# A change to a kernel

A Trainium2 kernel in raw Bass. Each change is traced through the code before it is run; then its result is given, and at the end why.

## The inputs

From the reference program:

~~~python
D_MODEL = 1024
BATCH = 1
SEQ = 256
DEPTH = 2
HEAD_DIM = 64
BLOCK = 128
LRU_WIDTH = D_MODEL // 2
LRU_BLOCKS = 8
LRU_BLOCK = LRU_WIDTH // LRU_BLOCKS
CONV_WIDTH = 4
LRU_C = 8.0
FOX_HEADS = (D_MODEL // 2) // HEAD_DIM
DIL_HEADS = (D_MODEL // 2) // HEAD_DIM
DIL_PATTERN = ((128, 1), (512, 4), (2048, 16))
SWA_Q_HEADS = (D_MODEL // 2) // HEAD_DIM
SWA_KV_HEADS = 2
SWA_WINDOW = 128
MEM_LEN = 256
XA_HEADS = 4
XA_HEAD_DIM = D_MODEL // XA_HEADS
D_FF = 4 * D_MODEL
ROPE_THETA = 10000.0
EPS = 1e-6
N_EVEN = (DEPTH + 1) // 2
N_ODD = DEPTH // 2
FOX_W = FOX_HEADS * HEAD_DIM
DIL_W = DIL_HEADS * HEAD_DIM
SWA_QW = SWA_Q_HEADS * HEAD_DIM
SWA_KW = SWA_KV_HEADS * HEAD_DIM
AB_IN = 2 * LRU_WIDTH + 3 * FOX_W + FOX_HEADS
AB_MIX = LRU_WIDTH + FOX_W
CD_IN = 3 * DIL_W + SWA_QW + 2 * SWA_KW
CD_MIX = DIL_W + SWA_QW
DEPTH_2 = 1
GRID_W = 64
N_Q_HEADS = 8
N_KV_HEADS = 2
ATTN_WIDTH = N_Q_HEADS * HEAD_DIM
KV_WIDTH = N_KV_HEADS * HEAD_DIM
Q_BLOCK = 128
DN_HEADS = 8
def setup_inputs(seed=0):
    out = dict(first_inputs(seed))
    for name, value in second_inputs(seed + 1).items():
        if name != "x":
            out[name + "_2"] = value
    return out
def setup_inputs(seed=0):
    import zlib
    import numpy as np
    out = dict(_drawn_inputs(seed))
    spreads = {}
    factors = {'lru_b_a': 8.0,
     'lru_b_i': 3.425,
     'cd_sink': 8.0,
     'xa_norm': 3.073,
     'b_ada_2': 5.005,
     'norm1_w_2': 3.358,
     'q_norm_w_2': 8.0,
     'k_norm_w_2': 8.0,
     'dn_norm_w_2': 7.719,
     'norm2_w_2': 3.332}
    for name, (base, spread) in spreads.items():
        noise = np.random.default_rng([zlib.crc32(name.encode()), seed]).standard_normal(out[name].shape)
        drawn = base * np.exp(spread * noise) if base else spread * noise
        out[name] = __import__('jax').numpy.asarray(drawn.astype(out[name].dtype))
    for name, factor in factors.items():
        out[name] = (out[name] * factor).astype(out[name].dtype)
    return out
~~~

## The kernel

This version passes the check below. Parts that the changes do not touch are left out, as marked.

~~~python
import itertools
import math
from contextlib import ExitStack
import numpy as np
import concourse.bass as bass
from concourse import mybir
F32 = mybir.dt.float32
ALU = mybir.AluOpType
ACT = mybir.ActivationFunctionType
AX = mybir.AxisListType
P = 128
S = 256
D = 1024
DC = D // P
TT = S // P
# ... lines 16 to 18 left out
NE = 16
CAP = 2 * S // NE
EG = P // CAP
NG = NE // EG
# ... lines 23 to 25 left out
UNIT = DC * 512
NB = 32
COLS = {}
NCOL = 0
# ... lines 30 to 38 left out
NCON = 0
for _name, _n in (("ones", P), ("eps", 1), ("ident", P), ("cum", 2 * P), ("slot", CAP), ("ehd", DC * 16), ("pile", NB),
# ... lines 41 to 44 left out
def constants():
# ... lines 46 to 53 left out
    put("pile", i[:, None] % NB == np.arange(NB)[None, :])
# ... lines 55 to 88 left out
    put("slot", np.broadcast_to(np.arange(1, CAP + 1), (P, CAP)))
# ... lines 90 to 93 left out
def dense_units(a):
# ... lines 95 to 104 left out
    matrix(a["ab_w_in"], 2560)
# ... lines 106 to 122 left out
    for c0 in (1280, 768, 1792, 0):
        unit(a["w_in_2"], 0, D, c0, 512)
    unit(a["w_kv_2"], 0, D, 0, 384)
    unit(a["w_in_2"], 0, D, 2304, 512)
    gates_at = len(units)
    unit(a["w_in_2"], 0, D, 2848, 512)
    unit(a["w_in_2"], 0, D, 3360, 512)
    for c0 in (3872, 4384):
        unit(a["w_in_2"], 0, D, c0, 512)
# ... lines 132 to 135 left out
def program(nc, a, out, plan):
    ctx = ExitStack()
    with ctx:
        def sb(name, n):
            return ctx.enter_context(nc.sbuf_tensor(name, [P, n], F32))
        def sem(name):
            return ctx.enter_context(nc.semaphore(name))
        ring = sb("ring", SLOTS * UNIT)
        xTt, hTt, side = sb("xT", DC * S), sb("hT", DC * S), sb("side", 2080)
        cols, cons, small_w = sb("cols", NCOL), sb("cons", NCON), sb("small_w", 64 + 256 + 128)
        arena, lru_w_, rtp = sb("arena", 13104), sb("lru_w", 1024), sb("root_pairs", 1024)
        more, rt, rs, sml = sb("more", 1280), sb("root", S), sb("rstd", S), sb("sml", 856)
        extra = sb("extra", UNIT)
        pb = ctx.enter_context(nc.psum_tensor("pb", [P, 8, 512], F32))
        def view(t, at, *shape):
            v = t[:, at:at + math.prod(shape)]
            if len(shape) == 2:
                return v.rearrange("p (a b) -> p a b", a=shape[0])
            if len(shape) == 3:
                return v.rearrange("p (a b c) -> p a b c", a=shape[0], b=shape[1])
            return v
        def col(name, i=0, n=1):
            at = COLS[name][0] + i
            return cols[:, at:at + n]
        def con(name, *shape):
            return view(cons, CONS[name][0], *(shape or (CONS[name][1],)))
        ident, ones, eps = con("ident"), con("ones"), con("eps")
        cum, neg = con("cum", 2, P), con("neg", 2, P)
        ehd = con("ehd", DC, 16)
        LATE, DEAD, LAST = CONS["rot1"][0], CONS["rot2"][0], NCON - UNIT // 2
        w_f, w_ba, w_rt = view(small_w, 0, DC, 8), view(small_w, 64, DC, 32), view(small_w, 320, DC, NE)
        xT, hT, memT = view(xTt, 0, DC, S), view(hTt, 0, DC, S), view(side, 0, DC, S)
        qT, kT, vt, yT = (view(arena, 2048 * i, *((2, 1024) if i == 2 else (DC, S))) for i in range(4))
        pr2, pr, pT = view(arena, 8192, 4, 2, S), view(arena, 9216, 2, 2, S), view(arena, 10240, 2, 512)
        sq, epsm = view(arena, 8192, DC, S), view(more, 1152, P)
        raw_x = view(arena, 6144, DC, S)
        up, uc = view(side, 0, 4, 259), view(side, 1040, 4, S)
        gt = view(arena, 6144, 4, S)
        lru_w = view(lru_w_, 0, 8, P)
        l_r, l_i, l_a = view(side, 0, 4, S), view(arena, 8192, 4, S), view(arena, 9216, 4, S)
        l_g = view(lru_w_, 0, 4, S)
        fz = [arena[0:8, 1024 + S * i:1024 + S * (i + 1)] for i in range(4)]
        fy = [arena[0:8, 3072 + S * i:3072 + S * (i + 1)] for i in range(4)]
        cc = view(arena, 3072 + 3 * S, S)
        zr, ra, rb = view(arena, 6144, 14, S), view(arena, 9728, 2, S), view(arena, 10240, 2, S)
        hid, hrelu = view(arena, 0, FC, S), view(more, 0, 2, 512)
        c_row = view(arena, 9216, D)
        us1, us2, us4 = view(arena, 11264, 4, S), view(arena, 10240, 4, S), view(arena, 8192, 4, S)
        ut = [view(arena, 12288, 4, P), view(lru_w_, 0, 4, P), view(lru_w_, 512, 4, P), view(rtp, 0, 4, P)]
        uz = [more[:, S * i:S * (i + 1)] for i in range(4)]
        wsum = [view(arena, 10240, 4, S), view(arena, 11264, 4, S), view(arena, 12288, 3, S)]
        hsum = [view(hTt, 512 * i, 4, P) for i in range(4)]
        vw = [view(arena, 6144, 4, S), view(arena, 7168, 4, S), view(arena, 10240, 4, S)]
        mw = [view(arena, 10752, 4, S), view(arena, 11776, 4, S), view(lru_w_, 0, 4, S)]
        mh = [view(more, 0, 4, P), view(more, 512, 4, P), view(rtp, 0, 4, P), view(rtp, 512, 4, P)]
        vh = [view(arena, 11264 + 512 * i, 4, P) for i in range(3)] + [view(more, 0, 4, P)]
        quarters = [more[:, S * i:S * (i + 1)] for i in range(4)]
        cv, cp = view(arena, 0, 12, S), view(arena, 8192, 12, 260)
        dz = view(arena, 6144, 4, S)
        tA, tB = view(arena, 7168, 4, S), view(arena, 8192, 4, S)
        cth, dzt = view(arena, 5120, 4, S), view(more, 0, 4, S)
        gq, gk, gv = view(side, 0, 4, S), view(arena, 3072, 2, S), view(arena, 3584, 2, P)
        ra2, rb2 = view(arena, 4096, 2, S), view(arena, 4608, 2, S)
        gaT, d_o = view(side, 1024, 4, S), view(side, 0, 4, S)
        ktok, vtok = view(arena, 9216, 2, 512), view(arena, 10240, 2, 512)
        sqk, gsq, gksq = view(arena, 7168, DC, S), view(lru_w_, 0, 4, S), view(rtp, 0, 2, S)
        s_A, s_L, s_R, s_tmp = arena[:, 7168:8192], arena[:, 8192:9216], arena[:, 11312:12336], arena[:, 3840:4096]
        s_RT = s_A
        Tc, T64 = view(arena, 12336, 16, NB), view(arena, 5120, 16, 2 * NB)
        Xc, X6c = view(rtp, 0, 16, NB), view(lru_w_, 0, 16, 2 * NB)
        d_qg, d_kg = view(cons, LATE, 8, P), view(cons, LATE + 1024, 8, P)
        d_kd, d_S = view(arena, 4096, 2, 8, HD), view(arena, 11312, 2, 8, HD)
        d_vf, d_vs, d_v2 = view(more, 0, 2, 8, HD), view(arena, 7168, 2, 8, HD), view(arena, 8192, 2, 8, HD)
        osq = view(arena, 8192, 4, S)
        dnT = view(arena, 3072, 4, S)
        h2t, xe = (lru_w_, rtp), (view(hTt, 0, 4, P), view(hTt, 512, 4, P))
        rw = [more[0:NE, S * i:S * (i + 1)] for i in range(4)]
        Ph, Pq = view(arena, 10240, 2, 512), view(side, 768, 2 * P)
        tg, hg = view(side, 0, S), view(side, 256, S)
        hgT, yq, PGq = view(side, 512, 2, P), view(side, 1024, S), view(side, 1280, S)
# ... lines 216 to 224 left out
        beta, gl, gct, ekd = small(2, NE), small(2, NE), small(2, NE), small(2, NE)
        sp_a = [small(2, NE) for _ in range(4)]
        alog = small(NE)
        betaF, betaS = small(2, 4, 2), small(2, 4, 2)
        aff, selc, selm, raff = small(2, NE), small(2, NE), small(2, NE), small(2)
        top8, warm, eps2, gg, spare = small(8), small(1), small(1), small(8), small(4)
        dk_shift, g16, warms = small(4), small(16), small(6)
        raw_n1 = view(side, 0, DC, 260)[:, :, 0:S + 1]
        shifts_rt, sh_rows, logits, root_tok, rstd_tok = small(NE), small(NE), small(2, NE), small(2), small(2)
# ... lines 234 to 245 left out
        def slot_at(i):
            return (ring, i * UNIT) if i < SLOTS else {SLOTS: (arena, 4096), SLOTS + 1: (arena, 0), XSLOT: (extra, 0)}[i]
# ... lines 248 to 250 left out
        def halves_at(i):
            if i == SLOTS + 2:
                return (arena, 8192), (cons, LAST)
            t, at = slot_at(i)
            return (t, at), (t, at + UNIT // 2)
        def slot_ap(u):
# ... lines 257 to 259 left out
            if u == NDENSE + TWICE:
                return [t[:, at + i:at + i + 256] for t, at, n in QUARTERS for i in range(0, n, 256)]
            if u >= NDENSE:
                return [t[:, at:at + UNIT // 2] for t, at in halves_at(slot_of[u])]
            t, at = slot_at(slot_of[u])
            return t[:, at:at + (nr // P) * ncol].rearrange("p (c n) -> p c n", n=ncol)
        ESLOT = [XSLOT, ASLOT, TSLOT, SLOTS, R1, SLOTS + 1, LSLOT, R0, GSLOT, SLOTS + 2]
        ONCE = len(ESLOT)
        TWICE = ONCE + 1
        QUARTERS = ((arena, 11264, 1792), (more, 1024, 256), (rt, 0, 256), (small_w, 64, 256), (side, 1536, 512), (hTt, 1024, 1024))
        PIECES = (cons, DEAD, 1024), (xTt, 0, 2048), (more, 0, 1024)
        for e in range(NE):
            for j in range(NU):
                i = NU * e + j
                units.append((a["w_experts"][i], D, 512))
                slot_of.append(SLOTS + 3 if i == ONCE else SLOTS + 5 if i == TWICE else ESLOT[(i - (i > ONCE) - (i > TWICE)) % len(ESLOT)])
        nth = [slot_of[:u + 1].count(slot_of[u]) for u in range(len(units))]
        sga, sgd = view(ring, GSLOT * UNIT, DC, S), view(ring, GSLOT * UNIT + DC * S, DC, S)
        loaded = [sem(f"slot_loaded{i}") for i in range(SLOTS + 6)]
        halves_in, sums_begun = sem("halves_loaded"), sem("sums_begun")
# ... lines 280 to 344 left out
        TOK = (slice(0, P), slice(P, S))
# ... lines 346 to 357 left out
        def block_of(layer, which):
            rows_ = kT if which == "k" else qT
            at_ = 4 * (which != "q0")
            return [rows_[:, at_ + 2 * f:at_ + 2 * f + 2, TOK[t]] for t in range(TT) for f in range(2)]
        ROTATED = [qT[:, 0:2, :], qT[:, 2:4, :], kT[:, 0:2, :], kT[:, 2:4, :], qT[:, 4:6, :], qT[:, 6:8, :], kT[:, 4:6, :]]
        def mixer_block(which):
            at_ = 4 if which == "kc" else 8
            return [zr[:, at_ + 2 * f:at_ + 2 * f + 2, TOK[t]] for t in range(TT) for f in range(2)]
        def hid_count(layer, i):
            return 30 * layer + 2 + 4 * i
        def wide_sum(k):
            return wsum[2][:, k, :] if k < 3 else rs[:, :]
# ... lines 370 to 374 left out
        pr3 = view(arena, 4096, 2, 2, S)
# ... lines 376 to 384 left out
        def copied(eng, *names):
            for name in names:
                b, _, use = fillings[name]
                eng.wait_ge(freed[b], use)
# ... lines 389 to 398 left out
        def _(pe):
            at, bank, hs = [0], [0], [0]
            def fill(name, b=None):
                if b is None:
                    b = bank[0]
                    bank[0] = (b + 1) % 4
                if taken[b]:
                    pe.wait_ge(freed[b], taken[b])
                taken[b] += 1
                fillings[name] = (b, None, taken[b])
                return pb[:, b, :]
            def mark(ins, name, complete=True, u=None):
                b, _, use = fillings[name]
                marks[b] += 1
                ins.then_inc(filled[b], 1)
                if complete:
                    fillings[name] = (b, marks[b], use)
                if u is not None:
                    unit_read[u] = (b, marks[b])
# ... lines 418 to 462 left out
            def rows(tag, lhs, w, u, c0, n):
                for t in range(TT):
# ... lines 465 to 468 left out
                    mark(last, f"{tag}{t}", u=u if t == TT - 1 else None)
            def twice(tag, w, middle=None):
                for g in range(2):
# ... lines 472 to 474 left out
                    for k in range(DC):
                        last = mm(ps[:, 0:S], w[:, k, g * P:(g + 1) * P], hT[:, k, :], k == 0, k == DC - 1)
# ... lines 477 to 676 left out
            def quad(q):
                return slice(CAP * q, CAP * q + CAP)
# ... lines 679 to 734 left out
            def begin_sums(quarters):
                for q in quarters:
                    for c in range(2):
                        last = nc.tensor.matmul(pb[:, 4 + q, c * S:(c + 1) * S], ident, xT[:, 2 * q + c, :], start=c == 0, stop=False,
                                                skip_group_check=True)
                return last
# ... lines 741 to 799 left out
            def cross_columns(layer, which, banks, middle=None):
# ... lines 801 to 810 left out
                for x in "1567423":
# ... lines 812 to 823 left out
                    for f in range(2):
                        for k in range(4):
# ... lines 826 to 828 left out
                            last = nc.tensor.matmul(ps[b][:, o:o + P], lhs[x][:, k, f * P:(f + 1) * P], rhs[x][:, k, :],
                                                    start=x in "156" and f == 0 and k == 0, stop=x not in "15" and k == 3,
                                                    skip_group_check=True)
# ... lines 832 to 881 left out
            def up_columns(layer, i, ready):
# ... lines 883 to 892 left out
                for x in "1567423":
# ... lines 894 to 905 left out
                    for f in range(2):
                        for k in range(4):
# ... lines 908 to 910 left out
                            last = nc.tensor.matmul(ps[b][:, o:o + P], lhs[x][:, k, f * P:(f + 1) * P], rhs[x][:, k, :],
                                                    start=x in "156" and f == 0 and k == 0, stop=x not in "15" and k == 3,
                                                    skip_group_check=True)
                    mark(last, name, True, u if x == "3" else None)
                    product_done["up", layer, i, x] = (banks[b], marks[banks[b]])
            def mlp(layer):
# ... lines 917 to 922 left out
                for i in range(8):
# ... lines 924 to 936 left out
                    for n in order:
# ... lines 938 to 944 left out
                        for k in range(4):
                            last = nc.tensor.matmul(pq[j[0]][:, FEAT[j[1]]], rows_[l](k), cols_[r](k),
                                                    start=g == 0 and k == 0 and n < 4, stop=g == 3 and k == 3,
                                                    skip_group_check=True)
# ... lines 949 to 961 left out
            def mixer_columns(which, banks, middle=None):
# ... lines 963 to 971 left out
                for x in "1567423":
# ... lines 973 to 984 left out
                    for f in range(2):
                        for k in range(4):
# ... lines 987 to 989 left out
                            last = nc.tensor.matmul(ps[b][:, o:o + P], lhs[x][:, k, f * P:(f + 1) * P], rhs[x][:, k, :],
                                                    start=x in "156" and f == 0 and k == 0, stop=x not in "15" and k == 3,
                                                    skip_group_check=True)
# ... lines 993 to 1104 left out
            def head_sums(tag, chunks, b=None):
                ps = fill(f"{tag}_sum", b)
                for c, sq_, count in sorted(chunks, key=lambda x: x[0] % 2):
                    r, j = divmod(c, 2)
                    pe.wait_ge(l2_sq, count)
                    last = nc.tensor.matmul(ps[quad(r), 0:S], ehd[:, j:j + 2, :].rearrange("p a b -> p (a b)"), sq_,
                                            start=j == 0, stop=j == 1, skip_group_check=True)
                mark(last, f"{tag}_sum")
            def head_spread(tag, order, inverse, count, banks):
                pe.wait_ge(inv_ready, count)
                ps = [fill(f"{tag}{r}", b) for r, b in zip(order, banks)]
                for j in range(2):
                    for i in range(2):
                        for n, r in enumerate(order):
                            pick = 32 * r + 2 * j + i
                            last = mm(ps[n][half(i), j * S:(j + 1) * S], ident[quad(r), pick:pick + 1].broadcast_to([32, HD]),
                                      inverse[quad(r), :], True, True)
                            if j == i == 1:
                                mark(last, f"{tag}{r}")
            def decay_rows(p, banks):
                ps = [fill(f"gr{2 * p + e}", banks[e]) for e in range(2)]
                for d in range(2):
                    for e in range(2):
                        pick = HD * e + 8 * d + 2 * p + e
                        rows_ = slice(HD * e, HD * e + NE)
                        last = mm(ps[e][:, 2 * d * P:2 * (d + 1) * P], ident[rows_, pick:pick + 1].broadcast_to([NE, P]),
# ... lines 1131 to 1133 left out
            def triangles(p, banks):
                ps = [fill(f"kk{2 * p + e}", banks[e]) for e in range(2)]
                for t in range(TT):
# ... lines 1137 to 1151 left out
            head_spread("l2", (2, 3, 0, 1), rs, 1, (None, None, 4, 5))
# ... lines 1153 to 1161 left out
            rows("av", hT, w, u, 2 * P, P)
# ... lines 1163 to 1170 left out
            for r in range(3):
                copied(pe, f"qn{r}")
                ps = fill(f"rotg{r}", 5 + r)
                mark(mm(ps, con("rot2"), PAIRS[r], True, True), f"rotg{r}")
# ... lines 1175 to 1186 left out
            def one(b, rows_, at, n, l, r):
                return mm(pb[rows_, b, at:at + n], l, r, True, True)
# ... lines 1189 to 1248 left out
            copied(pe, *(f"tok{i}{t}" for i in range(2) for t in range(TT)))
# ... lines 1250 to 1263 left out
            def attention_up(b, parts):
                ps = fill("au0", 7) if b == 0 and parts[0] == 0 else fill(f"au{b}") if b else pb[:, 7, :]
# ... lines 1266 to 1289 left out
            for b in range(2):
                ps = [fill(f"do{e}{b}", (0, 6)[e] + b) for e in range(2)]
                for c in (2 * b, 2 * b + 1):
                    for t in range(TT):
# ... lines 1294 to 1305 left out
            last = mm(ps[:, 0:NE], ones, sh_rows, True, True)
            mark(last, "shifts_rt")
            for b in (1, 2, 3):
# ... lines 1309 to 1311 left out
                if b == 2:
                    head_spread("on", range(2), rs, 3, (5, 6))
# ... lines 1314 to 1316 left out
                ps = fill(f"du{b}")
                for j in range(2):
                    for k in range(4):
                        last = mm(ps[:, j * S:(j + 1) * S], w[:, k, (2 * b + j) * P:(2 * b + j + 1) * P], dnT[:, k, :], k == 0, k == 3)
                mark(last, f"du{b}", u=u if b == 3 else None)
            columns("wo0_", sga, ready=lambda k: pe.wait_ge(mg_ready, k // 2 + 1))
# ... lines 1323 to 1338 stand in the diff
            ps = fill("wo1_0")
            for j in range(2):
                for k in range(DC):
                    last = mm(ps[:, j * S:(j + 1) * S], w[:, k, j * P:(j + 1) * P], sga[:, k, :], k == 0, k == DC - 1)
            mark(last, "wo1_0")
            route(range(0, 4))
            w = half_unit(u, 1).rearrange("p (k n) -> p k n", n=S)
            for j in range(2):
                ps = fill(f"wo1_{1 + j}")
                for k in range(DC):
                    last = mm(ps[:, 0:S], w[:, k, j * P:(j + 1) * P], sga[:, k, :], k == 0, k == DC - 1)
                mark(last, f"wo1_{1 + j}", u=u if j == 1 else None)
# ... lines 1351 to 1363 stand in the diff
                    last = nc.tensor.transpose(ps[:, c * P:(c + 1) * P], hT[:, 4 * i + c, t * P:(t + 1) * P], ident)
                mark(last, f"h2_{t}{i}")
            turn_row(0, 0)
            turn_row(1, 0)
            turn_row(0, 1)
            pe.wait_ge(aff_ready, 1)
            ps = fill("affT")
            for t in range(TT):
                last = nc.tensor.transpose(ps[0:NE, t * P:(t + 1) * P], aff[:, t, :], ident)
            mark(last, "affT")
            turn_row(1, 1)
            for q in range(4):
# ... lines 1376 to 1389 stand in the diff
                pe.wait_ge(P_ready, 1 if g == 0 else 2)
                for c in range(4):
                    if g == i == 0 and c == 2:
                        mark(last, "xe00")
                        ps = fill("xe00_second", 1)
                    for t in range(TT):
# ... lines 1396 to 1399 left out
            for e in range(NE):
                gate_up(e, (lambda: gather(0, 1, 2)) if e == 0 else None)
                if e % EG == EG - 1 and e < NE - 1:
# ... lines 1403 to 1408 left out
        def full(eng, name):
            b, m, _ = fillings[name]
            eng.wait_ge(filled[b], m)
            return pb[:, b, :], freed[b]
# ... lines 1413 to 1417 left out
        def _(sp):
# ... lines 1419 to 1449 left out
            for u in order:
# ... lines 1451 to 1471 left out
                if u == NDENSE + ESLOT.index(SLOTS):
                    sp.wait_ge(dn_ready, 2)
                    load_quarters(QUARTERS[:4], 0)
# ... lines 1475 to 1487 left out
                if u == NDENSE + ESLOT.index(SLOTS + 2):
                    full(sp, "router")
                if u == NDENSE + TWICE:
                    continue
                if u == NDENSE + ONCE:
                    full(sp, "h2_11")
                    load_quarters(QUARTERS[4:], sum(n for _, _, n in QUARTERS[:4]))
                    sp.wait_ge(sums_begun, 1)
                    sp.dma_start(xTt[:, 0:2048], w[:, 1024:3072]).then_inc(loaded[SLOTS + 3], 16)
                    full(sp, "selT")
                    sp.dma_start(more[:, 0:1024], w[:, 3072:4096]).then_inc(loaded[SLOTS + 3], 16)
                    continue
                if u == NDENSE + ESLOT.index(SLOTS + 2):
                    sp.dma_start(arena[:, 8192:8192 + UNIT // 2], w[:, 0:UNIT // 2]).then_inc(loaded[SLOTS + 2], 16)
# ... lines 1502 to 1524 left out
                if before in (up_unit[0, 0], up_unit[1, 0]):
                    full(sp, "norm_mlp0" if before == up_unit[0, 0] else "norm_mlp1")
                    sp.dma_start(c_row, c_d.rearrange("p k -> (p k)").unsqueeze(0).broadcast_to([P, D])).then_inc(c_row_in, 16)
                if u == GATES_AT:
                    store_blocks()
            for i in range(2):
                sp.wait_ge(fin_dve, i + 1)
                sp.wait_ge(fin_act, i + 1)
                sp.dma_start(out.rearrange("(c p) t -> p c t", p=P)[:, 4 * i:4 * i + 4, :], hT[:, 4 * i:4 * i + 4, :]).then_inc(out_sent, 16)
            sp.wait_ge(out_sent, 32)
        @block.gpsimd
        def _(pool):
# ... lines 1537 to 1569 left out
            for d in range(2):
                ins = nc.gpsimd.tensor_tensor(d_kd[:, d, :, :], ktok[:, d, :].rearrange("p (h x) -> p h x", h=8),
                                              ekd[:, d, 8 * d:8 * d + 8].unsqueeze(2).broadcast_to([P, 8, HD]), ALU.mult)
# ... lines 1573 to 1576 left out
        def _(act):
# ... lines 1578 to 1584 left out
            def copy(name, dst, src=lambda ps: ps, scale=1.0):
                ps, free = full(act, name)
                fn(dst, src(ps), ACT.Copy, scale=scale).then_inc(free, 1)
# ... lines 1588 to 1600 left out
            def root(tag):
                ps, free = full(act, f"norm_{tag}")
                fn(rt[:, :], ps[:, 0:S], ACT.Sqrt, scale=1.0 / D, bias=eps).then_inc(free, 1)
# ... lines 1604 to 1606 left out
            def shift(at):
                for c in range(DC):
                    shifted[0] += 1
                    act.wait_ge(hs_ready, shifted[0])
                    fn(hT[:, c, :], hT[:, c, :], ACT.Identity, bias=modc[:, at + c:at + c + 1]).then_inc(h_ready, 1)
# ... lines 1612 to 1684 left out
            act.dma_start(small_w[:, :], a["small_w"]).then_inc(small_w_in, 16)
# ... lines 1686 to 1717 left out
            def mem_squares(i):
                if i in (1, 2):
                    act.wait_ge(mem_in, 16)
                    c = 4 * i - 4
                    fn(hT[:, c:c + 4, :], memT[:, c:c + 4, :], ACT.Square).then_inc(norm_sq, 4)
# ... lines 1723 to 1725 left out
            def first_block(layer, which):
                b, m = product_done["cross", layer, which, "1"]
                act.wait_ge(filled[b], m)
                fn(block_of(layer, which)[1], pairs(pb[:, b, :])[:, 0, :].rearrange("p (f t) -> p f t", f=2), ACT.Copy).then_inc(q1_copied, 1)
            def last_block(layer, which):
                b, _, use = fillings[f"x{which}{layer}_0"]
                act.wait_ge(out_ready, blocks_out_of(layer, which, 2))
                fn(block_of(layer, which)[0], pairs(pb[:, b, :])[:, 0, :].rearrange("p (f t) -> p f t", f=2), ACT.Copy).then_inc(freed[b], 1)
            def cross(layer, added):
# ... lines 1735 to 1737 left out
                for j in range(2):
                    copy(f"xk{layer}_0_{j}", kT[:, 2 * j:2 * j + 2, :], pairs)
# ... lines 1740 to 1742 left out
                for i in range(2):
                    b, m = product_done["value", layer, i, 0]
                    act.wait_ge(filled[b], m)
                    fn(vt[:, 0, 512 * i:512 * i + S], pb[:, b, 0:S], ACT.Copy).then_inc(vp_ready, 1)
# ... lines 1747 to 1750 left out
            def up_squares(layer, i):
# ... lines 1752 to 1764 left out
                def square(z, f, t):
                    fn(hid[:, 4 * i + 2 * f:4 * i + 2 * f + 2, TOK[t]], pairs(z), ACT.Square).then_inc(hid_ready, 1)
                product("1")
                act.wait_ge(hid_ready, hid_count(layer, i - 1))
                fn(uz[0], pb[:, fills[0][0], FEAT[0]], ACT.Copy).then_inc(p1_copied, 1)
# ... lines 1770 to 1773 left out
                relu(uz[3], pb[:, fills[0][0], FEAT[0]], 0)
# ... lines 1775 to 1780 left out
            def mlp(layer):
# ... lines 1782 to 1788 left out
                for i in range(2):
# ... lines 1790 to 1793 left out
                    ps = pb[:, b, :]
# ... lines 1795 to 1806 left out
            def first_of_mixer(which, scale):
                b, m = product_done["mixer", which, "1"]
                act.wait_ge(filled[b], m)
                fn(mixer_block(which)[1], pb[:, b, FEAT[0]].rearrange("p (f t) -> p f t", f=2), ACT.Copy, scale=scale).then_inc(m1_copied, 1)
            def last_of_mixer(which, scale):
                b, _, use = fillings[f"cd_{which}0"]
                act.wait_ge(mout_ready, 2 * (MIXER.index(which) // 2) + 2)
                fn(mixer_block(which)[0], pb[:, b, FEAT[0]].rearrange("p (f t) -> p f t", f=2), ACT.Copy, scale=scale).then_inc(freed[b], 1)
# ... lines 1815 to 1828 left out
            fn(vt[:, 0, FEAT[0]], pb[:, b, FEAT[0]], ACT.Copy).then_inc(mv_copied, 1)
            first_of_mixer("qd", 0.125)
            last_of_mixer("qd", 0.125)
            for g in range(2):
                copy(f"cd_kd{g}", zr[:, 12 + g, :], lambda ps: ps[:, 0:S])
            def copy_values():
                for t in range(TT):
                    copy(f"cd_vd{t}", vt[:, t, 512:640], lambda ps: ps[:, 0:P])
# ... lines 1837 to 1840 left out
            fn(rt[:, :], ps[:, 0:S], ACT.Sqrt, scale=1.0 / D, bias=eps2).then_inc(free, 1)
# ... lines 1842 to 1854 left out
            copy("ba_parts", rt[:, :], lambda ps: ps[:, 0:S])
            ps, _ = full(act, "ba")
            fn(beta, ps[:, 0:64].rearrange("p (t n) -> p t n", t=2)[:, :, 0:NE], ACT.Tanh, scale=0.5).then_inc(ba_th, 1)
# ... lines 1858 to 1865 left out
            fn(alog, col("a_log", 0, NE), ACT.Exp).then_inc(sp_exp, 1)
            silu_tanh(0)
            for i in range(2):
                copy(f"dq{i}", cp[:, 2 * i:2 * i + 2, 2:2 + S], pairs)
# ... lines 1870 to 1872 left out
            copy("dv0", cp[:, 8:10, 2:2 + S], pairs)
            ps, free = full(act, "gcrow")
            for e in range(2):
                rows_ = slice(HD * e, HD * e + NE)
# ... lines 1877 to 1882 left out
            head_root("l2", rt, 4, 0.25, 0)
            copy("dv1", cp[:, 10:12, 2:2 + S], pairs)
# ... lines 1885 to 1895 left out
            copy("aq0", gq[:, 0:2, :], pairs)
            decay(6)
            decay(7)
            copy("aq1", gq[:, 2:4, :], pairs)
# ... lines 1900 to 1902 left out
            for g in range(2):
                copy(f"ak{g}", gk[:, g, :], lambda ps: ps[:, 0:S])
# ... lines 1905 to 1909 left out
            for t in range(TT):
                copy(f"av{t}", gv[:, t, :], lambda ps: ps[:, 0:P])
# ... lines 1912 to 1921 left out
            for g in (0, 1):
                copy(f"X5_{g}", Xc[rows_of(g ^ 1), :, :], lambda ps: block_cols(ps[rows_of(g ^ 1), :]))
            for t in range(TT):
                copy(f"tok0{t}", ktok[:, t, :])
            for t in range(TT):
                copy(f"tok1{t}", vtok[:, t, :], scale=0.5)
            act.wait_ge(t64_zero, 1)
            copy("T5_1", T64[rows_of(1), :, 0:NB], lambda ps: block_cols(ps[rows_of(1), :]), -1.0)
            for g in (0, 1):
                copy(f"TT5_{g}", d_TT[rows_of(g ^ 1), 1 - g % 2, :, rows_of(g)], lambda ps: block_cols(ps[rows_of(g ^ 1), :]), -1.0)
            for e in range(2):
                copy(f"X6_{e}0", X6c[HD:P, 8 * e:8 * e + 8, :], lambda ps: ps[HD:P, :].rearrange("p (n x) -> p n x", n=8))
            for e in range(2):
                copy(f"TT6_{e}0", d_TT[0:HD, 0, 8 * e:8 * e + 8, HD:P],
# ... lines 1936 to 1938 left out
            for e in range(2):
                copy(f"st{e}", d_S[half(e), e, :, :], lambda ps: ps[half(e), :].rearrange("p (n x) -> p n x", n=8))
            for b in range(2):
                for e in range(2):
                    copy(f"do{e}{b}", d_o[half(e), 2 * b:2 * b + 2, :], lambda ps: pairs(ps[half(e), :]))
            for r in range(2):
                copied(act, f"do0{r}", f"do1{r}")
                head_squares(osq[:, 2 * r:2 * r + 2, :], d_o[:, 2 * r:2 * r + 2, :])
            head_root("on", rt, 2, 1.0 / HD, 2)
            for c in range(DC):
                if c == 6:
# ... lines 1950 to 1955 stand in the diff
            act.wait_ge(rt_mx, 1)
            for t in range(TT):
                ins = fn(aff[:, t, :], logits[:, t, :], ACT.Exp, bias=nmx[:, 0, t:t + 1],
                         accum_out=raff[:, t:t + 1])
            ins.then_inc(rt_e, 1)
            for t, i in ((0, 0), (1, 0), (0, 1), (1, 1)):
                copy(f"h2_{t}{i}", h2t[t][:, 512 * i:512 * (i + 1)], scale=rstd_tok[:, t:t + 1])
# ... lines 1963 to 1971 left out
            copy("gt2_rows", rs[:, :], lambda ps: ps[:, 0:S])
            gathered(0, 0)
            for e in range(NE):
                ps, _ = full(act, f"gu{e}")
                fn(tg, ps[:, 0:S], ACT.Tanh, scale=0.5).then_inc(eth_ready, 1)
                if e % EG == EG - 1 and e < NE - 1:
                    gathered(1 + e // EG, 0)
                    gathered(1 + e // EG, 1)
                copy(f"pg{e}", PGq, lambda ps: ps[:, 0:S])
                copy(f"ht{e}", hgT, lambda ps: ps[:, 0:S].rearrange("p (c n) -> p c n", c=2))
            for i in (1, 3):
                ps, _ = full(act, f"sum{i}")
                fn(hT[:, 2 * i:2 * i + 2, :], pairs(ps), ACT.Copy).then_inc(fin_act, 1)
        @block.vector
        def _(dve):
# ... lines 1987 to 1992 left out
            def invert(tag):
                copied(dve, f"norm_{tag}")
                link(V.reciprocal(rs[:, :], rt[:, :]))
            def by_rstd(n):
                return rs[:, :].unsqueeze(1).broadcast_to([P, n, S])
            def norm(tag, gain, dst=None, signal=None):
                invert(tag)
                for c in range(DC):
                    V.scalar_tensor_tensor((hT if dst is None else dst)[:, c, :], xT[:, c, :], gain(c), rs[:, :],
                                           ALU.mult, ALU.mult).then_inc(h_ready if signal is None else signal, 1)
            def shifted_norm(tag, gain):
                invert(tag)
                for c in range(DC):
                    V.scalar_tensor_tensor(hT[:, c, :], xT[:, c, :], gain[:, c:c + 1], rs[:, :], ALU.mult, ALU.mult
# ... lines 2007 to 2033 left out
            def paired(items, more_=None):
                for item in items:
                    stage, p = item
                    for e in range(2):
                        n = first(item) + e
                        ps, free = full(dve, f"s{n}")
                        for qb in range(2):
                            nk = P if qb == 0 else S
                            start = col("sink", 2 * p + e) if stage == "swa" else NEG
                            ins = V.tensor_tensor_reduce(
                                out=pr2[:, n % 4, qb, 0:nk], in0=ps[:, qb * S:qb * S + nk],
                                in1=con(CAUSAL[stage], 2, S)[:, qb, 0:nk],
# ... lines 2046 to 2164 left out
            def sum_memory():
# ... lines 2166 to 2168 left out
                V.tensor_tensor(hT[:, 0, :], hT[:, 0, :], hT[:, 1, :], ALU.add).then_inc(sum_ready, 1)
            paired(FOX, sum_memory)
            invert("mem")
            for c in range(DC):
                V.scalar_tensor_tensor(raw(c), memT[:, c, :], col("mem_norm0", c), rs[:, :], ALU.mult, ALU.mult).then_inc(mn_ready, 1)
# ... lines 2174 to 2635 left out
            for c in range(DC):
                V.scalar_tensor_tensor(hT[:, c, :], xT[:, c, :], gg[:, c:c + 1], rs[:, :], ALU.mult, ALU.mult).then_inc(hs_ready, 1)
# ... lines 2638 to 2640 left out
            for f in range(4):
                ps, _ = full(dve, f"dk{f}")
                V.tensor_copy(dk_shift[:, f:f + 1], ps[:, S:S + 1])
                V.tensor_tensor(cp[:, 4 + f, 2:2 + S], ps[:, 0:S], rs[:, :], ALU.mult).then_inc(dk_scaled, 1)
# ... lines 2645 to 2732 left out
            def substitute(j):
                n, w = NB - 1 - j, j + 1
                tmp = s_tmp[:, 0:n * w].rearrange("p (a b) -> p a b", a=n)
                link(V.tensor_tensor(tmp, lower[:, j + 1:NB, j:j + 1].broadcast_to([P, n, w]),
                                     result[:, j:j + 1, 0:w].broadcast_to([P, n, w]), ALU.mult))
# ... lines 2738 to 2784 left out
            def by_beta(v, e):
                return v[:, e, :, :].rearrange("p c d -> p (c d)").unsqueeze(2).broadcast_to([P, 8, HD])
# ... lines 2787 to 2808 left out
            link(V.tensor_scalar(sh_rows, w_rt[:, 0, :], modc[:, 24:25], None, ALU.mult))
            for k in range(1, DC):
                ins = V.scalar_tensor_tensor(sh_rows, w_rt[:, k, :], modc[:, 24 + k:25 + k], sh_rows, ALU.mult, ALU.add)
# ... lines 2812 to 2815 left out
            V.tensor_copy(shifts_rt, ps[:, 0:NE]).then_inc(free, 1)
            copied(dve, "shifts_rt")
            head_inverse("on", rs, rt, 2)
# ... lines 2819 to 2831 left out
            for i, name in enumerate(("wo0_0", "wo0_1", "wo1_0", "wo1_1", "wo1_2")):
# ... lines 2833 to 2839 left out
                for c in two:
                    V.tensor_scalar(hT[:, c, :], xT[:, c, :], g2s[:, c:c + 1], None, ALU.mult).then_inc(h_ready, 1)
# ... lines 2842 to 2849 left out
            ps, free = full(dve, "router")
            for t in range(TT):
                ins = V.scalar_tensor_tensor(logits[:, t, :], ps[:, NE * t:NE * t + NE], rstd_tok[:, t:t + 1], shifts_rt,
                                             ALU.mult, ALU.add)
            ins.then_inc(free, 1)
            copied(dve, "router")
# ... lines 2856 to 2858 left out
            for t in range(TT):
# ... lines 2860 to 2862 left out
            V.tensor_copy(rw[0], ps[0:NE, 0:S]).then_inc(free, 1)
            copied(dve, "affT")
            for r in range(CAP // 8):
                now = rw[0] if r == 0 else rw[1]
                link(V.max(top8[0:NE, :], now))
                link(V.match_replace(rw[1], top8[0:NE, :], now, -1.0))
# ... lines 2869 to 2877 left out
            for e0, n in ((0, EG), (EG, NE - EG)):
                V.tensor_tensor(Ph[:, :, e0 * CAP:(e0 + n) * CAP].rearrange("p t (e r) -> p t e r", e=n),
                                con("slot").unsqueeze(1).unsqueeze(1).broadcast_to([P, TT, n, CAP]),
                                selc[:, :, e0:e0 + n].unsqueeze(3).broadcast_to([P, TT, n, CAP]), ALU.is_equal).then_inc(P_ready, 1)
            dve.wait_ge(P_ready, 2)
            def gated(e):
                V.tensor_tensor(Pq.rearrange("p (t q r) -> p t q r", t=TT, q=4),
                                Ph[:, :, e * CAP:(e + 1) * CAP].unsqueeze(2).broadcast_to([P, TT, 4, CAP]),
                                aff[:, :, e:e + 1].unsqueeze(3).broadcast_to([P, TT, 4, CAP]), ALU.mult).then_inc(PG_ready, 1)
# ... lines 2887 to 2891 left out
            for e in range(NE):
# ... lines 2893 to 2900 left out
                if e + 1 < NE:
# ... lines 2902 to 2906 left out
                V.tensor_tensor(yq, ps[:, 0:S], rs[:, :], ALU.mult).then_inc(free, 1)
            for i in (0, 2):
                ps, _ = full(dve, f"sum{i}")
                V.tensor_copy(hT[:, 2 * i:2 * i + 2, :], pairs(ps)).then_inc(fin_dve, 1)
def kernel(**inputs):
# ... lines 2912 to 2916 left out
    def spread(v):
        return np.broadcast_to(v.reshape(1, -1), (P, v.size))
# ... lines 2919 to 2937 left out
    def as_chunks(w):
        return w.reshape(DC, P, -1).transpose(1, 0, 2).reshape(P, -1)
    def grouped(w):
        return np.concatenate([w[:, 0:64], w[:, 0:64], w[:, 64:128], w[:, 64:128], w[:, 128:256]], axis=1)
    arrays = {
        "xT": np.ascontiguousarray(a["x"][0].T), "memT": np.ascontiguousarray(a["mem"][0].T),
        "cols": np.ascontiguousarray(np.concatenate([packed[n] for n in COLS], axis=1)),
        "cons": constants(),
        "small_w": np.ascontiguousarray(np.concatenate([
            as_chunks(a["ab_w_in"][0][:, 2560:2568]), as_chunks(a["w_in_2"][0][:, 2816:2848]),
            as_chunks(a["w_router_2"][0])], axis=1)),
        "lru_w": lru_w.reshape(P, -1),
    }
    up = np.stack([a["w_gate_2"][0], a["w_up_2"][0]], axis=1).reshape(NE, 2, 4, 2, P, 4, S)
    arrays["w_experts"] = np.concatenate([
        up.transpose(0, 2, 4, 3, 5, 1, 6).reshape(NE, 4, P, UNIT),
        a["w_down_2"][0].reshape(NE, 2, 4, P, D).transpose(0, 1, 3, 2, 4).reshape(NE, 2, P, UNIT)],
        axis=1).reshape(NE * 6, P, UNIT)
    weights = {name: a[name][0] for name in ("ab_w_in", "ab_w_out", "cd_w_in", "cd_w_out", "w_in_2",
# ... lines 2957 to 2960 left out
    weights["w_kv_2"] = grouped(a["w_in_2"][0][:, 512:768])
# ... lines 2962 to 2976 left out
~~~

## The check

Each version is built for the chip and then run in the instruction-level simulator with its race detector on. The run must end, and the outputs must be finite and agree with the reference within bounds. A version can fail by a data race, a semaphore race, a deadlock, NaN or inf, wrong values, a read of memory that it has not written, or a refusal by the build. The simulator fills memory that was never written with NaN and refuses most reads of bytes that still belong to an earlier tile. The race detector takes semaphore waits and drains, with what follows from them, as order. Queue order serves between TensorE's matmuls and transposes, except in the row-tile case below; on another engine it does not order a compute instruction's write after an earlier compute instruction's read, whatever the distance. It also counts as data races, when nothing orders them, two engines on one PSUM bank and 32-partition quadrant, reads included; two matmuls from different row tiles of one tiling mode into one bank and quadrant; and two Pool instructions in which different Q7 cores both read or both write the same 16 partitions, the cores being counted from each operand's start partition. A wait on an engine's compute instruction covers its earlier compute instructions. Most reads of SBUF or PSUM bytes last written under another tensor's name are refused, padding included.

## Change 1, to the kernel above

~~~diff
--- before.py
+++ after.py
@@ -1323,16 +1323,17 @@
             ready = chunk_wait(h_ready)
             def route(chunks):
                 if chunks[0] == 0:
-                    fill("router", 4)
+                    fill("router_parts", 5)
                 for k in chunks:
                     ready(k)
-                    for t in range(TT):
-                        nc.tensor.matmul(pb[:, 4, 16 * t:16 * t + 16], hT[:, k, TOK[t]], w_rt[:, k, :],
-                                         start=k == 0 and t == 0, stop=k == DC - 1, skip_group_check=True)
+                    last = nc.tensor.matmul(pb[quad(k % 4), 5, 0:S], w_rt[:, k, :].unsqueeze(1).broadcast_to([P, 2, NE]), hT[:, k, :],
+                                            start=k < 4, stop=k >= 4, skip_group_check=True)
+                if chunks[-1] == DC - 1:
+                    mark(last, "router_parts")
             def token_sums(k):
                 for t in range(TT):
                     last = nc.tensor.matmul(pb[:, 4, 32 + t:33 + t], sq[:, k, TOK[t]], ones[:, 0:1],
-                                            start=False, stop=k == DC - 1, skip_group_check=True)
+                                            start=k == 0 and t == 0, stop=k == DC - 1, skip_group_check=True)
                 return last
             _, u = take()
             w = half_unit(u, 0).rearrange("p (k n) -> p k n", n=S)
@@ -1351,13 +1352,19 @@
                 if j == 0:
                     route(range(4, 6))
                     pe.wait_ge(sum_ready, len(SUMMED) + 1)
+                    fill("router", 4)
                     token_sums(0)
             route(range(6, 7))
             pe.wait_ge(norm_sq, 8 * NORMS.index("n2") + 7)
             token_sums(6)
             route(range(7, 8))
             pe.wait_ge(norm_sq, 8 * NORMS.index("n2") + 8)
-            mark(token_sums(7), "router")
+            token_sums(7)
+            copied(pe, "router_parts")
+            for t in range(TT):
+                last = nc.tensor.matmul(pb[:, 4, 16 * t:16 * t + 16], rs[:, TOK[t]], con("pile")[:, 0:NE],
+                                        start=False, stop=True, skip_group_check=True)
+            mark(last, "router")
             def turn_row(t, i):
                 ps = fill(f"h2_{t}{i}")
                 for c in range(4):
@@ -1376,14 +1383,13 @@
                 fill(f"sum{q}", 4 + q)
             begin_sums(range(0, 1))
             gate_rows()
-            begin_sums(range(1, 3))
+            begin_sums(range(1, 4)).then_inc(sums_begun, 1)
             for name, n, src in (("selM", 1, rw[3]), ("selT", 2, rw[2])):
                 ps = fill(name)
                 pe.wait_ge(sel_ready, n)
                 for t in range(TT):
                     last = nc.tensor.transpose(ps[:, 16 * t:16 * t + 16], src[:, t * P:(t + 1) * P], ident[0:NE, 0:NE])
                 mark(last, name)
-            begin_sums(range(3, 4)).then_inc(sums_begun, 1)
             copied(pe, "h2_00", "h2_01", "h2_10", "h2_11")
             def gather(g, i, b=None):
                 ps = fill(f"xe{g}{i}", b)
@@ -1950,6 +1956,7 @@
                     fn(warm, eps, ACT.Sqrt)
                 copied(act, f"wo{c // 4}_{c % 4 // 2}" if c < 7 else "wo1_2")
                 fn(sq[:, c, :], xT[:, c, :], ACT.Square).then_inc(norm_sq, 1)
+            copy("router_parts", rs[:, :], lambda ps: ps[:, 0:S])
             ps, _ = full(act, "router")
             fn(root_tok, ps[:, 32:34], ACT.Sqrt, scale=1.0 / D, bias=eps).then_inc(rt_root, 1)
             fn(warm, eps, ACT.Exp)
~~~

### Trace

1. The diff, hunk by hunk.
 - PE `route`: takes bank 5 as `router_parts` instead of bank 4 as `router`. Per chunk k there is one matmul into `pb[quad(k % 4), 5, 0:S]`, with `w_rt` stationary (repeated twice) and `hT[:, k, :]` moving. A mark follows k=7. `token_sums` gets a start flag at k=0, t=0.
 - PE, second part: `fill("router", 4)` moves to just before `token_sums(0)`. After `token_sums(7)` come `copied(pe, "router_parts")`, two matmuls of `rs` with `pile` into bank 4 columns 0:32, then the `router` mark.
 - PE sums: `begin_sums(range(1, 4))` with `sums_begun` now precedes the selM/selT transposes.
 - ACT: copies bank 5 into `rs` after the eighth square and before `full(act, "router")`.

2. Arithmetic of the parts. CAP = 2·256/16 = 32, so `quad(q)` is partitions 32q to 32q+31. The stationary is [128, 2·16] = 32 columns, the moving operand is [128, 256], and the output is [32, 256]. k=0 writes partitions 0:32, k=3 writes 96:128, k=4 returns to 0:32, and k=7 to 96:128. Row 32q+16j+n holds expert n for chunks q and q+4. `put("pile", i[:, None] % NB == np.arange(NB)[None, :])` with columns 0:16 selects p % 32 = n, so only copy j=0 of each quadrant counts. `rs[:, TOK[t]].T @ pile[:, 0:16]` then gives [128 tokens, 16], summed over four quadrants and eight chunks. Columns 16t:16t+16 are those the DVE reads as `ps[:, NE * t:NE * t + NE]`. Values agree up to fp32 rounding.

3. Written-bits in bank 5. Does one quadrant's start erase another's sum? The Trainium skill's PSUM page says `first_mm` clears the 2 KiB bank only on the quadrants that the matmul writes. k=0..3 start in four distinct quadrants; k=4..7 have start False and add in columns 0:256. Nothing is erased. All 128 partitions × 256 columns are written before the copy.

4. Written-bits in bank 4. `token_sums(0)` at t=0 has start True and M=128, so it clears all four quadrants and writes column 32. At t=1 column 33 is clear and is overwritten. The calls for 6 and 7 add; chunk 0 carries the pre-summed squares awaited by `len(SUMMED) + 1`. The DVE lines that form those sums are left out, but this wait is unchanged. The pile matmuls, start False, find columns 0:32 clear and overwrite them. Old data there is harmless.

5. Row tiles. Every new matmul contracts 128 partitions, hence has one row position; only the column position moves. Two row tiles never meet in bank 5.

6. Operands. The output starts at 0/32/64/96. The stationary has a step-0 dimension: is that legal? It is an ordinary element step along the partition, and `ident[...].broadcast_to([32, HD])` already serves as a step-0 stationary. A third dimension is new among the printed stationaries (`ehd` is flattened first). The general operand form has room for it, and no printed check speaks against it; the builder's own treatment is not shown. A small doubt stays. ACT reading PSUM and writing SBUF fp32 is legal.

7. Bank 5 hand-over. Its earlier user was `head_spread("on", range(2), rs, 3, (5, 6))`. `fill("router_parts", 5)` waits `freed[5]` for all earlier takings. ACT's copy waits `filled[5]` at the k=7 mark and increments `freed[5]`. PE then waits on that count, and `fill("sum1", 5)` also requires it before `begin_sums` writes. PE writes to bank 5 and ACT's read of it are thus ordered. Increments of `freed[5]` by DVE and then ACT are separated by the fill wait, so no wait can be met by the wrong one.

8. Bank 4. `fill("router", 4)` comes before its first write, `token_sums(0)`. Automatic fills rotate through 0..3 only, so nothing takes bank 4 in between. While ACT reads bank 5, PE may write bank 4; those are different banks.

9. `rs`. Who held it? `head_inverse("on", rs, rt, 2)` on DVE wrote it, and PE read it in head_spread. ACT's write follows the PE mark after those reads. That mark follows `ready(7)`, which needs DVE's eighth `hT` write; a wait on a compute instruction covers DVE's earlier compute work. Lines 2842 to 2849 on DVE are left out and not guessed at. The printed DVE consumers after that point use `root_tok`, `rstd_tok` and logits. PE reads `rs` behind `copied(pe, "router_parts")`. ACT's next write of `rs`, `copy("gt2_rows", ...)`, comes after `full(act, "router")`, which is marked on the last PE read. All three hazards on printed lines are closed by waits.

10. `pile` still intact? The sizes before it are 128+1+128+256+32+128 = 673, so it spans 673:705. rot1 and rot2 are not among the first seven names, hence LATE and DEAD are at least 705. `d_kg` ends at LATE+2048 within `cons`, so NCON ≥ 2753 and LAST ≥ 705. The DMA into `LAST` thus starts behind `pile`. `w_rt` is `small_w` 320:448, while the quarter load covers 64:320, so it too survives.

11. Deadlock? PE waits norm_sq for squares 7 and 8, then the ACT copy. ACT issues eight squares, then the copy, whose mark PE issued in `route(range(7, 8))` before waiting for the copy. ACT then waits `router`, which PE issues next. The chain has no cycle.

12. Moved `sums_begun`. SP then overwrites `xTt[:, 0:2048]`. Could a reader remain? PE's identity matmuls for quarters 0..3 all precede the increment, the last of them carrying it. ACT's squares are covered by PE's norm_sq wait, and DVE's `xT` reads for `hT` by `ready(7)`. selM/selT read `rw`, not `xT`. The DMA into `more`, where `rw` lives, still waits `full(sp, "selT")`. Bank 7's fill, `fill(f"sum{q}", 4 + q)`, stands before all `begin_sums`. The earlier release loses no needed order on printed lines.

13. Weighing. The riskiest new access is ACT's write of `rs` followed by PE's read; `copied(pe, "router_parts")` and ACT's wait on the k=7 mark close it. The remaining doubts are the three-dimensional stationary in the builder and unseen DVE use of `rs`. The forecast is that the version passes.

Verdict before the run: it passes the check (chance of passing: 86 in 100).

### Result

The version was refused by the build.

~~~text
AssertionError: matmul: the stationary operand (lhsT) lowers to [[448, 128], [0, 2], [1, 16]], which must be a [K, M] pattern with exactly one free dimension (got 3 dims including the partition dim); slice or rearrange lhsT so its free dims merge (the compiler back end: "RHS AP can only have one free dimension")
  line 2981, in kernel: program(nc, aps, out, plan)
  line 398, in program: @block.tensor
  line 1345, in _: route(range(0, 4))
  line 1329, in route: last = nc.tensor.matmul(pb[quad(k % 4), 5, 0:S], w_rt[:, k, :].unsqueeze(1).broadcast_to([P, 2, NE]), hT[:, k, :],
~~~

## Trying a fix

The message names `route` and the stationary `w_rt[:, k, :].unsqueeze(1).broadcast_to([P, 2, NE])`. It lowers to `[[448, 128], [0, 2], [1, 16]]`: 128 partitions, then a repeat of step 0 beside a run of 16. These cannot merge, and a stationary may have only one free dimension. Step 6 left this open; the added matmul set it off. The second copy feeds no result: `pile` columns 0:16 are zero on the upper 16 rows of each quadrant. It only makes those rows written and finite. A repair has to supply this with one contiguous run. For k below 4, `w_rt[:, k:k + 2, :]` merges to 32 columns, as `ehd` does. From k=4 on, 16 columns suffice, and the pair from k=7 would pass the end of `w_rt`. The other new stationary, `rs[:, TOK[t]]`, already has one free dimension.

~~~diff
--- before.py
+++ after.py
@@ -1327,5 +1327,7 @@
                 for k in chunks:
                     ready(k)
-                    last = nc.tensor.matmul(pb[quad(k % 4), 5, 0:S], w_rt[:, k, :].unsqueeze(1).broadcast_to([P, 2, NE]), hT[:, k, :],
+                    n = 2 if k < 4 else 1
+                    at_ = CAP * (k % 4)
+                    last = nc.tensor.matmul(pb[at_:at_ + n * NE, 5, 0:S], w_rt[:, k:k + n, :].rearrange("p a b -> p (a b)"), hT[:, k, :],
                                             start=k < 4, stop=k >= 4, skip_group_check=True)
                 if chunks[-1] == DC - 1:
~~~

The first four matmuls start and write all 32 rows of their quadrants, 128 rows in all. Those for k=4 to 7 add only to the lower 16 rows, where the experts lie. The upper rows keep finite cross products, which `pile` multiplies by zero. The contraction stays at 128 partitions, so no second row tile appears. The new risk is a 16-row output starting at 96; omitted uses of `rs` remain the other doubt. Both look small. Chance of passing: 85 in 100.

The patched version passed the check.

The run confirms that the one-run stationaries are accepted, the 16-row output at 96 included, and that the values agree; the patched version was not run on a chip. The patch cures the fault for the check and keeps all the change set out to do. It gives up only the repeated copy: the spare rows now hold the products of the router weights of chunk k + 1 with `hT[:, k, :]`, for k from 0 to 3. The try asked for "one contiguous run", which is more than the rule needs: the message asks for one free dimension, and a contiguous run is one way to have it. The earlier `sums_begun` passed with the rest, not alone.

## Why change 1 failed

The rule that decides is the builder's own: a matmul's stationary operand is a [K, M] pattern with exactly one free dimension. Two [step, count] free dimensions of several elements each merge only where the outer step equals the inner step times the inner count. Here that needs 1 × 16 = 16, and the repeat has 0. Before the change the router's stationary was `hT[:, k, TOK[t]]`, one run of 128 elements, and `w_rt[:, k, :]` was the moving operand.

On a chip. The build refuses this version, so no program exists and nothing reaches a chip.

The trace in hindsight. Step 6 reached the right operand but gave the doubt too little weight. It likened the operand to `ident[quad(r), pick:pick + 1].broadcast_to([32, HD])`, but that has one free dimension of step 0; a step of 0 alone was not the obstacle, the number of free dimensions that do not merge was. It then took room in the general operand form as permission. The Trainium skill's SBUF page gives that form for compute operands in general; the narrower limit on a matmul's stationary comes from the build.

Writing out the pairs and testing whether they merge would have shown two free dimensions. The printed `ehd[:, j:j+2, :].rearrange("p a b -> p (a b)")` flattens its stationary first, a difference the step noticed and then set aside as "A small doubt".

Step 9 lists DVE consumers too narrowly: `V.tensor_tensor(yq, ps[:, 0:S], rs[:, :], ALU.mult)` also reads `rs`, though its value is meant to come from the later `gt2_rows` copy. The refused build ran none of the ordering claims in steps 7 to 12; the patched version leaves those waits as the change had them, and it passed.

To carry over. When a change builds a matmul's stationary operand with a broadcast or a multi-dimensional slice, write out its [step, count] pairs and check that the free dimensions merge into one. A step-0 repeat around a run of several elements does not merge, while a single element broadcast along one dimension does.
